# A change to a kernel

A Trainium2 kernel in raw Bass. Each change is traced through the code before it is run; then its result is given, and at the end why.

## The inputs

From the reference program:

~~~python
D_MODEL = 2048
BATCH = 1
SEQ = 256
DEPTH = 1
CHUNK = 64
N_MEM = 256
N_BRANCH = 3
D_CONV = D_MODEL // 2
CONV_WIDTH = 31
ATTN_HEAD_DIM = 64
D_ATTN = D_MODEL // 2
N_ATTN_HEADS = D_ATTN // ATTN_HEAD_DIM
LEFT_CHUNKS = 8
BAND = LEFT_CHUNKS + 1
MAX_REL = 256
N_MEM_HEADS = 4
D_MEM = D_MODEL // 2
MEM_HEAD_DIM = D_MEM // N_MEM_HEADS
D_FF = ((8 * D_MODEL // 3 + 255) // 256) * 256
FFN_CONV_WIDTH = 3
D_IN = 2 * D_CONV + 3 * D_ATTN + D_MEM + N_BRANCH * D_MODEL
SPLITS = (2 * D_CONV, 2 * D_CONV + 3 * D_ATTN, 2 * D_CONV + 3 * D_ATTN + D_MEM)
EPS = 1e-6
NEG_INF = -1e30
HEAD_DIM = 64
N_MIXERS = 4
HEADS_PER_MIXER = 8
GROUP_WIDTH = HEADS_PER_MIXER * HEAD_DIM
MIX_WIDTH = N_MIXERS * GROUP_WIDTH
N_HEADS_TOTAL = N_MIXERS * HEADS_PER_MIXER
SCALE = HEAD_DIM ** -0.5
REL_BUCKETS = 32
REL_MAX_DIST = 2048
DILATED_CONFIGS = ((128, 1), (512, 4), (2048, 16))
SWA_WINDOW = 128
SWA_KV_HEADS = 2
MOBA_BLOCK = 256
MOBA_TOPK = 3
NSA_KV_HEADS = 2
NSA_CMP_BLOCK = 32
def setup_inputs(seed=0):
    out = dict(first_inputs(seed))
    for name, value in second_inputs(seed + 1).items():
        if name != "x":
            out[name + "_2"] = value
    return out
def setup_inputs(seed=0):
    import zlib
    import numpy as np
    out = dict(_drawn_inputs(seed))
    spreads = {}
    factors = {'mem_norm_g': 7.987,
     'gate_b': 2.787,
     'conv_b': 2.804,
     'conv_ln_b': 5.496,
     'rel_bias': 4.691,
     'ffn_conv_b': 2.709,
     'norm1_g_2': 8.0,
     'norm2_g_2': 3.362,
     'nsa_pe_k_2': 8.0,
     'nsa_cmp_w1_k_2': 2.932,
     'nsa_cmp_w2_k_2': 2.779,
     'sinks_2': 64.0,
     'mix_norm_g_2': 8.0,
     'final_g_2': 7.968}
    for name, (base, spread) in spreads.items():
        noise = np.random.default_rng([zlib.crc32(name.encode()), seed]).standard_normal(out[name].shape)
        drawn = base * np.exp(spread * noise) if base else spread * noise
        out[name] = __import__('jax').numpy.asarray(drawn.astype(out[name].dtype))
    for name, factor in factors.items():
        out[name] = (out[name] * factor).astype(out[name].dtype)
    return out
~~~

## The kernel

This version passes the check below. Parts that the changes do not touch are left out, as marked.

~~~python
from contextlib import ExitStack, contextmanager
import numpy as np
import concourse.bass as bass
from concourse import mybir
F32 = mybir.dt.float32
F32R = mybir.dt.float32r
U32 = mybir.dt.uint32
ALU = mybir.AluOpType
ACT = mybir.ActivationFunctionType
AX = mybir.AxisListType
P = 128
S = 256
D = 2048
DC = D // P
# ... lines 15 to 19 left out
FC = DFF // P
G1 = FC // 4
# ... lines 22 to 26 left out
SPL = 4
AHEAD = SPL - 1
# ... lines 29 to 72 left out
class Tile:
    def __init__(self, k, i=None, n=0, body=None):
        self.k, self.i, self.n, self.body = k, i, n, k if body is None else body
    def __add__(self, m):
        return Tile(self.k + m, self.i, self.n, self.body)
    def plus(self, value, slope):
        return value if self.i is None else value + slope * self.i
    def count(self):
        return self.plus(self.k + 1, self.n)
    def emptied(self, who):
        if self.i is None:
            return OWN[:max(self.k + 1, 0)].count(who)
        each = OWN[self.body:self.body + self.n].count(who)
        if each == 0:
            return OWN[:self.k + 1 + self.n].count(who)
        return OWN[:self.k + 1 + self.n].count(who) - each + each * self.i
class Tally:
# ... lines 90 to 98 left out
    def loop(self, i, per, rounds):
        self.i, self.per, began = i, per, self.n
        yield
        assert self.n - began == per, (self.n - began, per)
        self.i, self.n = None, began + per * rounds
def wait(eng, sem, value):
    if not isinstance(value, int) or value > 0:
        eng.wait_ge(sem, value)
# ... lines 107 to 133 left out
Q2, K2, V2 = 0, 16, 48
# ... lines 135 to 152 left out
    out, at = [], 0
    for kind, _, c in SECOND:
        out.append(at)
        at = at if (kind == "quad" and c < 3) or (kind == "three" and c < 2) else 1 - at
# ... lines 157 to 181 left out
NORMS = [("mem", 16), ("x", 16), ("lnmean", 8), ("lnvar", 8), ("ffn", 16), ("final", 16),
         ("norm1", 16), ("mixb", 4), ("mixd", 4), ("mixa", 4), ("mixc", 4), ("norm2", 16), ("final2", 16)]
NORM_AT = {n: k for k, (n, _) in enumerate(NORMS)}
# ... lines 185 to 189 left out
RUN = ["mem", "x", "ffn", "final", "norm2", "final2"]
# ... lines 191 to 205 left out
ADA_FIRST = 6
ADA_EACH = 9
def ada_place(k):
    return None if k % 4 == 3 else k - k // 4
def build(nc, tiles, ada_tiles, x_d, mem_d, params_d, crow_d, rel_rev, onehot_d, maskrow_d, ident_d,
          cmpmask_d, tab_d, sinks_d, rbias_d, router_d, gd_d, w2_d, pe_d, grp_d, tri_d, out, fbias_d):
    with ExitStack() as ctx:
# ... lines 213 to 223 left out
        w_hi = sb("w_hi", [P, SPL, 2048], F32R)
        w_lo = sb("w_lo", [P, SPL, 2048], F32R)
        a_both = sb("a_both", [P, 2, DC, S], F32R)
        a_hi, a_lo = a_both[:, 0, :, :], a_both[:, 1, :, :]
        h_hi = sb("h_hi", [P, 4, S], F32R)
        h_lo = sb("h_lo", [P, 4, S], F32R)
        par = sb("par", [P, NPAR])
        ones = sb("ones", [P, P])
# ... lines 232 to 235 left out
        mod = sb("mod", [P, 96])
        scale1 = sb("scale1", [P, DC])
        scale2 = sb("scale2", [P, DC])
        ada_acc = sb("ada_acc", [P, ADA_EACH])
        gain1 = sb("gain1", [P, DC])
# ... lines 241 to 243 left out
        psT = ps("psT", [P, 2, 1024])
        psY = ps("psY", [P, 4, 512])
        psS = psY[:, 0:2, :]
        psP = psY[:, 2, :]
        psO = psY[:, 3, :]
        psN = psO[:, 0:S]
# ... lines 250 to 252 left out
        hi_done, lo_done, used = sem("tile_hi_done"), sem("tile_lo_done"), sem("tile_multiplied")
        emptied = {"A": sem("sums_emptied_act"), "D": sem("sums_emptied_dve")}
        L = {n: sem(f"loaded_{n}") for n in
             ("par", "par_mem", "mem0", "mem1", "mem2", "mem3", "x", "x_again", "ident", "tables", "sinks", "cmp", "gd", "router", "crow")}
        names = ["ones_set", "squares_ready", "sums_part", "variance_ready", "std_ready", "normed_ready",
# ... lines 258 to 264 stand in the diff
                 "tokens_turned", "tokens_copied", "perms_ready", "perms_turned", "rows_ready", "perms_copied",
                 "rows_copied", "gathered", "window_hi", "window_lo", "expert_silu", "expert_hidden",
                 "expert_turned", "expert_down", "group_out", "output_stored", "final_ready", "masks_set", "c_act",
                 "mean_sums", "lanes_added", "ffn_lower", "ffn_y", "gates_half", "lower_copied", "lower_pairs", "gated_product", "gate_done", "glu_done", "wo_added", "pool_step", "last_squares", "gain_squares", "gain_lanes",
                 "gain_last_squares", "gain_sums", "rstd_ready", "normed_pairs", "tail_chunk",
                 "carried", "pre_ready", "rstd_columns", "rstd_columns_copied", "conv_lane", "centred_lane", "first_hi", "first_lo"]
        W = {n: sem(n) for n in names}
# ... lines 272 to 274 left out
        def pc(name, j=None, n=1):
            at, width = PCOL[name]
            if j is None:
                return par[:, at:at + width]
            return par[:, at + j:at + j + n] if isinstance(j, int) else par[:, bass.ds(j + at, n)]
        def chunks(a, n):
            return pool[:, a:a + n, :]
        def flat(a, n):
            return pool[:, a:a + n, :].rearrange("p c s -> p (c s)")
# ... lines 284 to 291 left out
        H = 32
        ADA, CROW = (0, 8, 62), 52
        US, YS, HF = 20, 25, 48
        LANE, GAIN_SQ, FINAL_LANE, GAIN_LANE = 72, 62, 70, 71
        VAR2, RSTD2 = 16, 17
        PRE = 0
# ... lines 298 to 300 left out
        ROWS = 72
# ... lines 302 to 336 left out
        def _(sp):
            def load_tile(t):
                wait(sp, lo_done, (t + -RAW).count())
# ... lines 340 to 344 left out
            def load_bias(units, u, at, scratch):
# ... lines 346 to 348 left out
                wait(sp, W["max_ready"], at + u - 1)
# ... lines 350 to 366 left out
            for g in range(4):
                sp.dma_start(chunks(MEMX + 4 * g, 4), mem_d[:, 4 * g:4 * g + 4, :]).then_inc(L[f"mem{g}"], 16)
# ... lines 369 to 381 left out
            def load_ada(j, slot, i=None):
                if i is None:
                    wait(sp, W["ada_done"], j - 2)
                else:
                    sp.wait_ge(W["ada_done"], i * ADA_EACH + (j - 2))
# ... lines 387 to 412 left out
            def load_expert(at, e, part):
                s, j = EXPERTS[e]
                for k in range(4):
                    t = Tile(at + k)
                    wait(sp, lo_done, (t + -RAW).count())
# ... lines 418 to 425 left out
            for p in range(8):
                sp.wait_ge(W["final_ready"], p + 1)
                sp.dma_start(out[:, 2 * p:2 * p + 2, :], chunks(PRE + 2 * p, 2)).then_inc(W["output_stored"], 16)
            sp.wait_ge(W["output_stored"], 128)
        @block.scalar
        def _(act):
            def split(t):
                if t.i is None and t.k >= NT:
                    return
                wait(act, used, (t + -SPL).count())
                act.wait_ge(landed[t.k % RAW], t.plus(16 * (t.k // RAW + (t.k % RAW > 1)), 16 * (t.n // RAW)))
                nc.scalar.activation(w_hi[:, t.k % SPL, :], raw[:, t.k % RAW, :], ACT.Copy).then_inc(hi_done, 1)
# ... lines 438 to 479 left out
            def square(name, g, src, sq=SQ):
                at = SQ_AT[name] + g
                wait(act, W["sums_part"], at - 1)
                nc.scalar.activation(chunks(sq + 4 * (at % 2), 4), (cv[:, 4 * g:4 * g + 4, :] if name == "lnvar" else chunks(src + 4 * g, 4)),
                                     ACT.Square).then_inc(W["squares_ready"], 1)
            def group_squares(name, g, src, sq):
                if g == 0:
                    wait(act, W["sums_part"], SQ_AT[name])
                if g == 2:
                    act.wait_ge(W["lanes_added"], 3 * RUN.index(name) + 1)
                nc.scalar.activation(chunks(sq + 4 * (g % 2), 4), chunks(src + 4 * g, 4), ACT.Square)\
                    .then_inc(W["squares_ready"], 1)
            def last_square(name, c, src, sq):
                if c == 0:
                    act.wait_ge(W["lanes_added"], 3 * RUN.index(name) + 2)
# ... lines 495 to 505 left out
            def pair_waits(name, c):
                act.wait_ge(W["normed_pairs"], 8 * FAST.index(name) + c // 2 + 1)
            def hi_pairs(name, src):
                for c in range(0, DC, 2):
                    pair_waits(name, c)
                    nc.scalar.activation(a_hi[:, c:c + 2, :], chunks(src + c, 2), ACT.Copy).then_inc(W["act_hi_ready"], 2)
# ... lines 512 to 516 left out
            def std(name):
                act.wait_ge(W["variance_ready"], NORM_AT[name] + 1)
# ... lines 519 to 526 left out
            def attend(units, at, scratch, ticks=None):
                n = len(units)
                for u in range(n + 3) if ticks is None else ticks:
                    if u >= 3:
# ... lines 531 to 533 left out
                        wait(act, W["pv_ready"], at + v - 1)
# ... lines 535 to 574 left out
            for k in range(HC):
# ... lines 576 to 579 left out
                if k == 1:
                    act.dma_start(chunks(X, DC), x_d).then_inc(L["x"], 16)
# ... lines 582 to 613 left out
            for n in range(2 * HC):
# ... lines 615 to 619 left out
                nc.scalar.activation(pool[:, GLU + n % 4, :], lower_sums(t), ACT.Copy).then_inc(W["lower_copied"], 1)
# ... lines 621 to 631 left out
            for n in range(3 * DC):
# ... lines 633 to 639 left out
                nc.scalar.activation(pool[:, gate_slot(n), :], lower_sums(t), ACT.Copy).then_inc(W["lower_copied"], 1)
# ... lines 641 to 645 left out
            def lower_pair(name, k):
# ... lines 647 to 650 left out
                wait(act, W["gated_product"], n - 1)
# ... lines 652 to 687 left out
            for k in range(DC):
                split(Tile(BASE["wo"] + k) + AHEAD)
                act.wait_ge(emptied["D"], OWN[:BASE["wo"] + k + 1].count("D"))
                if k >= 12:
                    last_square("ffn", k - 12, H, SQ)
                elif k % 4 == 3:
                    group_squares("ffn", k // 4, H, SQ)
                nc.scalar.activation(pool[:, PRE + k, :], pool[:, H + k, :], ACT.Identity, bias=zero,
# ... lines 696 to 698 left out
            hi_pairs("ffn", PRE)
            def up_lower(t, k, g, half):
                act.wait_ge(W["pairs_read"], 4 * g + (2 * half + k // 2 + 1))
                act.wait_ge(used, (t + k).count())
                nc.scalar.activation(us[:, k, 2:2 + S], psT[:, (t + k).k % 2, S:2 * S], ACT.Copy).then_inc(W["ffn_lower"], 1)
# ... lines 704 to 708 left out
            def up_silu(k, g, half):
                act.wait_ge(W["taps_done"], 8 * g + (4 * half + k + 1))
                nc.scalar.activation(pool[:, YS + k, :], pool[:, YS + k, :], ACT.Silu).then_inc(W["silu_done"], 1)
            def hidden_hi(t, g):
                act.wait_ge(W["pairs_read"], 4 * g + 6)
                act.wait_ge(used, t.count())
                nc.scalar.activation(h_hi[:, :, :], chunks(HF, 4), ACT.Copy).then_inc(W["hidden_hi"], 1)
            def ffn_groups():
                b = BASE["ffn"]
                for n in range(8):
                    half, k = n // 4, n % 4
                    t = Tile(b + 4 * half)
                    split(t + k + AHEAD)
                    up_lower(t, k, 0, half)
# ... lines 723 to 733 stand in the diff
                            up_silu(3, i, 1)
                        elif n in (2, 4):
                            up_silu(n - 1, i + 1, 0)
                        elif n == 10:
                            up_silu(1, i + 1, 1)
# ... lines 739 to 747 stand in the diff
                    if k < 3:
                        split(Tile(b + 12 * G1 - 4 + k) + AHEAD)
                        act.wait_ge(emptied["D"], OWN[:b + 12 * G1 - 3 + k].count("D"))
                        if k == 2:
                            for c in range(4):
                                gain_square(k, c)
                        group_squares("final", k, H, US)
# ... lines 755 to 757 left out
                        continue
                    for c in range(4):
                        if c < 3:
                            act.wait_ge(W["tail_chunk"], c + 1)
                        else:
                            act.wait_ge(emptied["D"], OWN[:b + 12 * G1].count("D"))
                        last_square("final", c, H, US)
# ... lines 765 to 768 left out
            act.wait_ge(W["variance_ready"], NORM_AT["norm1"] + 1)
            nc.scalar.activation(pool[:, VAR2, :], pool[:, VAR2, :], ACT.Sqrt, bias=zero, scale=1.0 / D)\
                .then_inc(W["std_ready"], 1)
            std("final")
            split(Tile(BASE["two"] + 2))
            act.wait_ge(used, BASE["two"])
            hi_shifted("norm1", PRE, mod[:, 0:16])
            act.wait_ge(W["bias_rows_copied"], 1)
            act.dma_start(fbias_d, flat(ROWS, 2)[0:32, :].unsqueeze(1).to_broadcast([32, P, 512]))\
                .then_inc(W["bias_rows_stored"], 16)
            act.wait_ge(L["gd"], 16)
            hflat = h_hi[:, :, :].rearrange("p c s -> p (c s)")
            nc.scalar.activation(hflat[:, 0:384], flat(GDRAW, 2)[:, 0:384], ACT.Copy).then_inc(W["gd_hi"], 1)
            def mix_squares(m):
# ... lines 783 to 785 left out
                nc.scalar.activation(chunks(SQM, 4), chunks(Q2 + MIX_Q[m], 4), ACT.Square)\
                    .then_inc(W["squares_ready"], 1)
            def mix_hi(m):
# ... lines 789 to 791 left out
                for c in range(4):
                    act.wait_ge(W["normed_ready"], PRE_AT[name] + c + 1)
                    dst = h_hi[:, c, :] if m == "b" else a_hi[:, 4 * "dac".index(m) + c, :]
                    nc.scalar.activation(dst, pool[:, q + c, :], ACT.Copy).then_inc(W["act_hi_ready"], 1)
            def cmp_hi(r):
# ... lines 797 to 799 left out
                nc.scalar.activation(hflat[:, 512:992], flat(KP, 2)[:, 0:480], ACT.Copy).then_inc(W["cmp_hi"], 1)
            for n, (kind, dest, x) in enumerate(SECOND):
# ... lines 802 to 828 left out
                elif kind == "rows":
# ... lines 830 to 835 left out
                    else:
                        nc.scalar.activation(pool[:, dest, :], sums, ACT.Copy, scale=x).then_inc(emptied["A"], 1)
# ... lines 838 to 845 left out
            nc.scalar.activation(hflat[:, 0:256], flat(RRAW, 1)[:, 0:256], ACT.Copy).then_inc(W["router_hi"], 1)
# ... lines 847 to 861 left out
            nc.scalar.activation(ident_r[:, :], ident[:, :], ACT.Copy).then_inc(W["ident_r_set"], 1)
# ... lines 863 to 875 left out
            nc.scalar.activation(cs, pairs[:, 3 * S:3 * S + 12], ACT.Copy).then_inc(W["perms_copied"], 1)
# ... lines 877 to 879 left out
            def expert_silu(e):
                s, j = EXPERTS[e]
                act.wait_ge(used, gate_at(e) + 4)
                wait(act, W["expert_hidden"], e)
# ... lines 884 to 888 left out
            def expert_hi(e):
# ... lines 890 to 898 left out
                ins.then_inc(W["hidden_hi"], 1)
            def window_hi(s):
                for b in range(4):
                    act.wait_ge(W["gathered"], 4 * s - 3 + b)
                    nc.scalar.activation(xw_hi[:, 4 * b:4 * b + 4, :].rearrange("p c s -> p (c s)"), psY[:, b, :],
                                         ACT.Copy).then_inc(W["window_hi"], 1)
# ... lines 905 to 941 left out
        def _(pe):
            def idle_products(n, into=None):
                for _ in range(n):
                    nc.tensor.matmul(psS[:, 1, 0:P] if into is None else into, ones[:, :], ones[:, :],
                                     start=True, stop=True)
            def begin(t):
                pe.wait_ge(lo_done, t.count())
                for who in "AD":
                    wait(pe, emptied[who], (t + -2).emptied(who))
            def three(ps_out, w, x_hi, x_lo, k, first, last):
                slot = w.k % SPL
                wh, wl = w_hi[:, slot, k * P:k * P + P], w_lo[:, slot, k * P:k * P + P]
# ... lines 954 to 959 left out
            def both(dst, w, a, k, first, last):
                slot = w.k % SPL
                wh, wl = w_hi[:, slot, k * P:k * P + P], w_lo[:, slot, k * P:k * P + P]
# ... lines 963 to 1008 left out
            def token_major(t):
                begin(t)
                slot = t.k % SPL
                for tt in range(2):
                    dst = psT[:, t.k % 2, tt * P:tt * P + P]
                    for k in range(DC):
                        xh, xl = a_hi[:, k, tt * P:tt * P + P], a_lo[:, k, tt * P:tt * P + P]
                        wh, wl = w_hi[:, slot, k * P:k * P + P], w_lo[:, slot, k * P:k * P + P]
# ... lines 1017 to 1020 left out
            def quad_part(t, j, s):
                pe.wait_ge(lo_done, (t + j).count())
                if j == 0:
                    for who in "AD":
                        wait(pe, emptied[who], (t + (-5 if s else -2)).emptied(who))
                slot = (t + j).k % SPL
                for i in range(4):
                    k = 4 * j + i
                    for tt in range(2):
                        dst = psT[:, s, tt * 512:tt * 512 + 512]
                        xh, xl = a_hi[:, k, tt * P:tt * P + P], a_lo[:, k, tt * P:tt * P + P]
                        wh, wl = w_hi[:, slot, 512 * i:512 * i + 512], w_lo[:, slot, 512 * i:512 * i + 512]
# ... lines 1033 to 1074 left out
            def run_lane(name, lane, into=psN, start=True):
                wait(pe, W["variance_ready"], NORM_AT[name])
                pe.wait_ge(W["lanes_added"], 3 * RUN.index(name) + 3)
                nc.tensor.matmul(into, ones[:, :], pool[:, lane, :], start=start, stop=False)
            def run_last(name, c, sq, into=psN):
                pe.wait_ge(W["last_squares"], 4 * RUN.index(name) + c + 1)
# ... lines 1081 to 1088 left out
            def norm(name, sq=SQ, into=psN):
                wait(pe, W["variance_ready"], NORM_AT[name])
# ... lines 1091 to 1094 left out
            def attend(units, at, scratch, q0, k0, v0, outs, ticks=None):
                n = len(units)
                for u in range(n + 4) if ticks is None else ticks:
                    if u < n:
                        unit, slot = units[u], (at + u) % 2
                        mem = u >= 2 and units[u - 2]["kind"] == "mem"
                        wait(pe, W["exp_ready"] if mem else W["max_ready"], at + u - 1)
# ... lines 1102 to 1116 left out
                    if 3 <= u < n + 3:
# ... lines 1118 to 1120 left out
                        wait(pe, W["probs_copied"], at + v)
# ... lines 1122 to 1131 left out
                    if u >= 4:
# ... lines 1133 to 1136 left out
                        if part in (None, 0):
                            wait(pe, W["head_out"], outs + outs_before(units, v))
# ... lines 1139 to 1188 left out
            pe.wait_ge(W["variance_ready"], 2)
# ... lines 1190 to 1213 left out
            nc.tensor.matmul(psN, ones[:, :], var[:, :], start=True, stop=True).then_inc(W["mean_sums"], 1)
            for k in range(4, HC):
                half_width(Tile(BASE["ya"] + k), 0)
            for k in range(HC):
                half_width(Tile(BASE["ym"] + k), 8, None if k else "om")
                if k == 1:
                    pe.wait_ge(W["variance_ready"], NORM_AT["lnvar"])
                    pe.wait_ge(W["centred_lane"], 1)
                    nc.tensor.matmul(psN, ones[:, :], pool[:, SQLN, :], start=True, stop=True).then_inc(W["sums_part"], 2)
# ... lines 1223 to 1226 left out
            with pe.Fori(0, 2) as i:
                for k in range(4):
                    wide_major(Tile(BASE["wo"] + 4 + k, i, 4), 8)
            for k in range(4):
                wide_major(Tile(BASE["wo"] + 12 + k), 8)
                if k == 1:
                    run_lane("ffn", LANE)
# ... lines 1234 to 1236 left out
            idle_products(14)
            def ffn_groups():
                b = BASE["ffn"]
                begin(Tile(b))
                begin(Tile(b + 1))
# ... lines 1242 to 1249 left out
                with pe.Fori(0, G1 - 1) as i:
                    t = Tile(b + 8, i, 12)
                    for k in range(4):
                        wide_major(t + k)
                    pe.wait_ge(W["hidden_lo"], i + 1)
                    for k in range(4):
# ... lines 1256 to 1268 stand in the diff
                for c in range(4):
# ... lines 1270 to 1277 stand in the diff
                last.then_inc(W["gain_sums"], 1)
                idle_products(14)
            ffn_groups()
            hh = h_hi[:, :, :].rearrange("p c s -> p (c s)")
            hl = h_lo[:, :, :].rearrange("p c s -> p (c s)")
            def narrow(n, fresh=None, part=range(DC)):
                for k in part:
                    chunk_split(fresh, k)
                    wh, wl = hh[:, k * n:k * n + n], hl[:, k * n:k * n + n]
                    nc.tensor.matmul(psO[0:n, 0:S], wh, a_hi[:, k, :], start=k == 0, stop=False)
                    nc.tensor.matmul(psO[0:n, 0:S], wh, a_lo[:, k, :], start=False, stop=False)
                    last = nc.tensor.matmul(psO[0:n, 0:S], wl, a_hi[:, k, :], start=False, stop=k == DC - 1)
# ... lines 1290 to 1295 left out
            def gelu_turned(r):
                pe.wait_ge(W["cmp_gelu"], 2 * r + 2)
                nc.tensor.transpose(psP[:, P:P + 2 * NCMP], c_g, ident[0:2 * NCMP, 0:2 * NCMP])\
                    .then_inc(W["cmp_gelu_turned"], 1)
            def cmp_out(r):
                pe.wait_ge(W["cmp_gelu_copied"], r + 1)
                if r == 0:
                    nc.tensor.matmul(psP[:, 0:2 * NCMP], flat(28, 1)[:, 0:P], c_gt, start=True, stop=True)\
# ... lines 1304 to 1306 left out
                for j in range(2):
                    last = nc.tensor.matmul(psP[0:NCMP, 64 * j:64 * j + 64], c_gt[:, NCMP * j:NCMP * j + NCMP],
                                            flat(28, 1)[:, P:P + 64], start=True, stop=True)
                last.then_inc(W["cmp_out"], 1)
            def second_half(n, half):
# ... lines 1312 to 1314 left out
                if n == 3 and half == 0:
                    idle_products(9)
# ... lines 1317 to 1330 left out
                elif kind == "cmp":
                    pe.wait_ge(W["cmp_lo"], what + 1)
                    for k in range(8 * half, 8 * half + 8):
# ... lines 1334 to 1336 left out
                        wh, wl = w_hi[:, t.k % SPL, k * P:k * P + P], w_lo[:, t.k % SPL, k * P:k * P + P]
# ... lines 1338 to 1348 left out
                else:
                    tt = half
                    for kk in range(DC):
# ... lines 1352 to 1362 left out
                        wh, wl = w_hi[:, t.k % SPL, at:at + right - left], w_lo[:, t.k % SPL, at:at + right - left]
# ... lines 1364 to 1368 left out
            def second_ticks(n, half):
                for m in "bdac":
                    if n == MIX_STEP[m] + 1 and half == 0:
                        pe.wait_ge(W["variance_ready"], NORM_AT["mix" + m] + 1)
# ... lines 1373 to 1376 left out
            def mix_sums(m):
# ... lines 1378 to 1380 left out
                pe.wait_ge(W["variance_ready"], NORM_AT[name])
# ... lines 1382 to 1385 left out
            for n in range(len(SECOND)):
# ... lines 1387 to 1394 left out
                if n == 7:
                    pe.wait_ge(W["gd_lo"], 1)
                    pe.wait_ge(W["variance_ready"], NORM_AT["norm1"] + 1)
# ... lines 1398 to 1409 left out
            pe.wait_ge(W["variance_ready"], NORM_AT["norm2"] + 1)
            pe.wait_ge(W["ident_r_set"], 1)
            def turned_tokens(n):
                wait(pe, W["tokens_copied"], n - 3)
# ... lines 1414 to 1463 left out
            def big_part(t, part, j):
                for n in range(4):
                    dst = psT[:, part, S * n:S * n + S]
                    for i in range(4):
                        k = 4 * j + i
                        wh, wl = weights(t, 512 * i + P * n, P)
# ... lines 1470 to 1473 left out
            def window_part(t, part, j, half):
                dst = psT[:, part, 512 * half:512 * half + 512]
                for i in range(4):
                    k = 4 * j + i
                    wh, wl = weights(t, 512 * i, 512)
# ... lines 1479 to 1482 left out
            def expert_part(e, part, k):
# ... lines 1484 to 1486 left out
                if k == 0:
                    wait(pe, W["expert_hidden"] if part else W["expert_silu"], e)
# ... lines 1489 to 1501 left out
            def window_down(e, n):
# ... lines 1503 to 1505 left out
                if n == 0:
                    pe.wait_ge(W["hidden_lo"], G1 + e + 1)
                    pe.wait_ge(W["expert_down"], 4 * s)
                for c in range(4):
                    wh, wl = weights(t, 512 * c, 512)
# ... lines 1511 to 1515 left out
            def big_down(e, n):
# ... lines 1517 to 1519 left out
                if n == 0:
                    wait(pe, W["group_out"], 4 * j)
                    if e == NE - 1:
                        idle_products(12, psY[:, 3, 0:P])
                    pe.wait_ge(W["hidden_lo"], G1 + e + 1)
                    pe.wait_ge(W["window_lo"], 4 * min(j + 1, 3))
                else:
                    wait(pe, W["expert_down"], 4 * j + n - 1)
                for c in range(4):
                    dst = psY[:, 2 * (n % 2) + c // 2, S * (c % 2):S * (c % 2) + S]
                    for k in range(4):
                        wh, wl = weights(t, 512 * k + P * c, P)
# ... lines 1532 to 1569 left out
        def _(dve):
            step = Tally(W["dve_step"])
            def link(ins):
                dve.wait_ge(step.sem, step.add(ins))
            def lo(t):
                if t.i is None and t.k >= NT:
                    return
                dve.wait_ge(hi_done, t.count())
                nc.vector.tensor_tensor(w_lo[:, t.k % SPL, :], raw[:, t.k % RAW, :],
                                        w_hi[:, t.k % SPL, :].bitcast(F32), ALU.subtract).then_inc(lo_done, 1)
# ... lines 1580 to 1595 left out
            def root_both():
                dve.wait_ge(W["gain_sums"], 1)
                nc.vector.tensor_scalar(var[:, :], psN, 1.0 / D, EPS, ALU.mult, ALU.add)\
                    .then_inc(W["variance_ready"], 1)
                dve.wait_ge(W["variance_ready"], NORM_AT["final"] + 1)
                nc.vector.scalar_tensor_tensor(pool[:, VAR2, :], var[:, :], EPS * D, psM, ALU.mult, ALU.add)\
                    .then_inc(W["variance_ready"], 1)
                dve.wait_ge(W["std_ready"], NORM_AT["final"])
# ... lines 1604 to 1632 left out
            def attend(units, at, scratch, q0, ticks=None):
                n = len(units)
                for u in range(n + 4) if ticks is None else ticks:
                    if u < n:
                        unit, slot = units[u], (at + u) % 2
                        dve.wait_ge(W["scores_ready"], at + u + 1)
                        wait(dve, W["probs_transposed"], at + u - 3)
# ... lines 1640 to 1696 left out
            nc.vector.memset(ones[:, :], 1.0).then_inc(W["ones_set"], 1)
# ... lines 1698 to 1738 left out
            for k in range(HC):
# ... lines 1740 to 1745 left out
                if k == 7:
                    dve.wait_ge(W["rstd_columns"], 1)
                    nc.vector.tensor_copy(rcol, psP[:, 0:2]).then_inc(W["rstd_columns_copied"], 1)
# ... lines 1749 to 1802 left out
            for i in range(4):
                for k in range(12):
                    n = 12 * i + k
                    t = Tile(BASE["gates"] + n)
                    for j, tap in taps[len(taps) * k // 12:len(taps) * (k + 1) // 12]:
# ... lines 1808 to 1810 left out
                        if tap == 0:
                            wait(dve, W["conv_done"], c)
# ... lines 1813 to 1850 left out
            nc.vector.tensor_scalar(rstd[:, :], psN, 1.0 / HALF, None, ALU.mult).then_inc(W["variance_ready"], 1)
            dve.wait_ge(W["variance_ready"], NORM_AT["lnmean"] + 1)
# ... lines 1853 to 1869 left out
            with dve.Fori(0, DC // 4) as i:
                for k in range(4):
                    t = Tile(BASE["wo"] + k, i, 4)
                    dve.wait_ge(used, t.count())
                    h = pool[:, bass.ds(4 * i + (H + k), 1), :]
# ... lines 1875 to 1877 left out
                    lo(t + AHEAD)
# ... lines 1879 to 1881 left out
            by_pairs("ffn", PRE, rstd[:, :])
            nc.vector.memset(us[:, :, 0:2], 0.0).then_inc(W["pairs_read"], 2)
            def ada_dot(n, i=None):
                slot = n % 3
                if i is None:
                    dve.wait_ge(ada_landed[slot], 16 * (n // 3 + 1))
                else:
                    dve.wait_ge(ada_landed[slot], i * (16 * ADA_EACH // 3) + 16 * ((ADA_FIRST + n) // 3 + 1))
                buf = flat(ADA[slot], 8)
                nc.vector.tensor_tensor_reduce(out=buf, in0=buf, in1=flat(CROW, 8), scale=1.0, scalar=0.0,
                                               op0=ALU.mult, op1=ALU.add, accum_out=ada_acc[:, n:n + 1])\
# ... lines 1893 to 1899 stand in the diff
                u = us[:, k, 2:2 + S]
                nc.vector.tensor_tensor(u, psT[:, (t + k).k % 2, 0:S], u, ALU.add).then_inc(emptied["D"], 1)
            def up_taps(k, g, half):
                f = 8 * g + (4 * half + k)
                dve.wait_ge(W["ffn_y"], 8 * g + (4 * half + k + 1))
# ... lines 1905 to 1908 left out
            def up_pair(k, g, half):
                dve.wait_ge(W["silu_done"], 4 * g + (2 * half + k // 2 + 1))
                nc.vector.tensor_tensor(pool[:, HF + 2 * half + k // 2, :], pool[:, YS + k, :], pool[:, YS + k - 1, :], ALU.mult)\
                    .then_inc(W["pairs_read"], 1)
            def add_down(t, k):
                dve.wait_ge(used, (t + k).count())
                a = flat(H + 4 * k, 4)
                nc.vector.tensor_tensor(a, psT[:, (t + k).k % 2, :], a, ALU.add).then_inc(emptied["D"], 1)
            def hidden_lo(g):
                dve.wait_ge(W["hidden_hi"], g + 1)
                nc.vector.tensor_tensor(h_lo[:, :, :], chunks(HF, 4), h_hi[:, :, :].bitcast(F32), ALU.subtract)\
                    .then_inc(W["hidden_lo"], 1)
                dve.wait_ge(W["hidden_lo"], g + 1)
            def ffn_groups():
                b = BASE["ffn"]
                for n in range(8):
                    if n >= 8 - ADA_FIRST:
                        ada_dot(n - (8 - ADA_FIRST))
                    if n:
                        up_taps((n - 1) % 4, 0, (n - 1) // 4)
                    if n in (3, 5, 7):
                        up_pair((n - 2) % 4, 0, (n - 2) // 4)
# ... lines 1931 to 1939 stand in the diff
                            if n == 0:
                                up_taps(3, i, 1)
                            elif n <= 4:
                                up_taps(n - 1, i + 1, 0)
                            elif n >= 9:
                                up_taps(n - 9, i + 1, 1)
                            if n == 1:
                                up_pair(3, i, 1)
                            elif n in (3, 5):
                                up_pair(n - 2, i + 1, 0)
                            elif n == 11:
# ... lines 1951 to 1978 stand in the diff
                        for c in range(4):
                            h = pool[:, H + 12 + c, :]
                            ins = nc.vector.tensor_tensor(h, psT[:, t.k % 2, c * S:c * S + S], h, ALU.add)
# ... lines 1982 to 1990 stand in the diff
            by_pairs("norm1", PRE, pool[:, RSTD2, :], bias=mod[:, 0:16])
            lo(Tile(BASE["two"] + 2))
            dve.wait_ge(W["gd_hi"], 1)
            hl = h_lo[:, :, :].rearrange("p c s -> p (c s)")
            hh = h_hi[:, :, :].rearrange("p c s -> p (c s)").bitcast(F32)
            nc.vector.tensor_tensor(hl[:, 0:384], flat(GDRAW, 2)[:, 0:384], hh[:, 0:384], ALU.subtract)\
                .then_inc(W["gd_lo"], 1)
            def cmp_in(r):
                wait(dve, W["cmp_lo"], r)
                src = pool[:, V2 + 8 if r else K2 + 9, :]
                into = flat(KP, 2)[:, 0:480].rearrange("p (c n) -> p c n", c=DC)
                for j in range(2):
                    rows = src[64 * j:64 * j + 64, :].rearrange("p (m c q) -> p q c m", c=8, q=2)
                    for q in range(2):
                        for a in range(2):
                            pe_r = flat(29, 1)[64 * j:64 * j + 64, 32 * r + 16 * a:32 * r + 16 * a + 16]
                            ins = nc.vector.tensor_tensor(
                                into[64 * q:64 * q + 64, 8 * a:8 * a + 8, NCMP * j:NCMP * j + NCMP],
                                rows[:, q, :, a:a + NCMP],
                                pe_r.rearrange("p (c q) -> p q c", q=2)[:, q, :].unsqueeze(2).to_broadcast([64, 8, NCMP]),
                                ALU.add)
                ins.then_inc(W["cmp_in"], 1)
            def cmp_lo(r):
                dve.wait_ge(W["cmp_hi"], r + 1)
                nc.vector.tensor_tensor(hl[:, 512:992], flat(KP, 2)[:, 0:480], hh[:, 512:992], ALU.subtract)\
# ... lines 2016 to 2028 left out
            def gelu_copied(r):
                dve.wait_ge(W["cmp_gelu_turned"], r + 1)
                nc.vector.tensor_copy(c_gt, psP[:, P:P + 2 * NCMP]).then_inc(W["cmp_gelu_copied"], 1)
# ... lines 2032 to 2043 left out
            def mix_variance(m):
                name = "mix" + m
                dve.wait_ge(W["sums_part"], SQ_AT[name] + 1)
                nc.vector.tensor_scalar(var[:, :], psM, 2.0 / HALF, EPS, ALU.mult, ALU.add)\
                    .then_inc(W["variance_ready"], 1)
            def mix_normed(m):
                name, q = "mix" + m, Q2 + MIX_Q[m]
                dve.wait_ge(W["std_ready"], NORM_AT[name])
# ... lines 2052 to 2062 left out
            for n, (kind, what, x) in enumerate(SECOND):
# ... lines 2064 to 2075 left out
                if n == 11:
                    dve.wait_ge(W["std_ready"], NORM_AT["norm1"])
                    nc.vector.reciprocal(rstd[:, :], var[:, :]).then_inc(W["rstd_ready"], 1)
                    dve.wait_ge(W["rstd_ready"], ROOT_AT["final"] + 1)
# ... lines 2080 to 2200 left out
            def expert_lo(e):
                s, j = EXPERTS[e]
                dve.wait_ge(W["hidden_hi"], G1 + e + 1)
# ... lines 2204 to 2208 left out
                ins.then_inc(W["hidden_lo"], 1)
            def window_lo(s):
                for b in range(4):
                    dve.wait_ge(W["window_hi"], 4 * s - 3 + b)
                    nc.vector.tensor_tensor(xw_lo[:, 4 * b:4 * b + 4, :].rearrange("p c s -> p (c s)"), psY[:, b, :],
                                            xw_hi[:, 4 * b:4 * b + 4, :].rearrange("p c s -> p (c s)").bitcast(F32),
                                            ALU.subtract).then_inc(W["window_lo"], 1)
# ... lines 2216 to 2255 left out
        def _(pl):
# ... lines 2257 to 2265 left out
            step = Tally(W["pool_step"])
            def link(ins):
                pl.wait_ge(step.sem, step.add(ins))
            def lane_group(g, sq, lane, sem):
# ... lines 2270 to 2275 left out
                pl.wait_ge(W[sem], (3 * RUN.index(LANES[sem]) if sem == "lanes_added" else 0) + g)
# ... lines 2277 to 2401 left out
    part = [two[:, o[n]:o[n + 1]] for n in range(17)]
# ... lines 2403 to 2463 left out
~~~

## The check

Each version is built for the chip and then run in the instruction-level simulator with its race detector on. The run must end, and the outputs must be finite and agree with the reference within bounds. A version can fail by a data race, a semaphore race, a deadlock, NaN or inf, wrong values, a read of memory that it has not written, or a refusal by the build. The simulator fills memory that was never written with NaN and refuses most reads of bytes that still belong to an earlier tile.

## Change 1, to the kernel above

~~~diff
--- before.py
+++ after.py
@@ -258,7 +258,7 @@
                  "act_hi_ready", "act_lo_ready", "scores_ready", "max_ready", "exp_ready", "recip_ready",
                  "probs_ready", "probs_transposed", "probs_copied", "pv_ready", "head_out", "centered",
                  "conv_in", "conv_done", "dve_step", "merged_ready", "taps_done",
-                 "silu_done", "pairs_read", "hidden_hi", "hidden_lo", "ada_done", "bias_rows", "bias_rows_copied",
+                 "silu_done", "pairs_read", "hidden_hi", "hidden_lo", "last_hidden_hi", "last_hidden_lo", "ada_done", "bias_rows", "bias_rows_copied",
                  "bias_rows_stored", "gd_hi", "gd_lo", "gd_sums", "gd_sigmoid", "gd_turned", "gd_ready", "cmp_in", "cmp_hi", "cmp_lo",
                  "cmp_gelu", "cmp_tanh", "cmp_gelu_turned", "cmp_gelu_copied", "cmp_out", "cmp_ready", "cv_silu", "router_hi",
                  "router_lo", "router_sums", "router_sigmoid", "router_turned", "one_hot", "group_counts", "group_ids", "ident_r_set",
@@ -723,11 +723,16 @@
                     if n in (2, 4, 6):
                         up_silu((n - 1) % 4, 0, (n - 1) // 4)
                     up_last_tap(t, k, 0, half)
-                with act.Fori(0, G1 - 1) as i:
+                def ffn_group(i, b8, last):
                     for n in range(12):
-                        t, k = Tile(b + 8 + 4 * (n // 4), i, 12, b + 8), n % 4
+                        t, k = b8 + 4 * (n // 4), n % 4
                         half = 0 if n < 4 else 1
                         split(t + k + AHEAD)
+                        if last and n == 11:
+                            act.wait_ge(W["pairs_read"], 4 * G1 + 1)
+                            act.wait_ge(used, (b8 + 7).count())
+                            nc.scalar.activation(h_hi[:, 0:3, :], chunks(HF, 3), ACT.Copy)\
+                                .then_inc(W["last_hidden_hi"], 1)
                         if n // 4 != 1:
                             up_lower(t, k, i + 1, half)
                         if n == 0:
@@ -739,9 +744,13 @@
                         if n // 4 != 1:
                             up_last_tap(t, k, i + 1, half)
                         if n == 1:
-                            hidden_hi(Tile(b + 7, i, 12, b + 8), i)
+                            hidden_hi(b8 + -1, i)
+                with act.Fori(0, G1 - 2) as i:
+                    ffn_group(i, Tile(b + 8, i, 12, b + 8), False)
+                ffn_group(G1 - 2, Tile(b + 8 + 12 * (G1 - 2)), True)
                 up_silu(3, G1 - 1, 1)
-                hidden_hi(Tile(b + 12 * G1 - 5), G1 - 1)
+                act.wait_ge(W["pairs_read"], 4 * G1 + 2)
+                nc.scalar.activation(h_hi[:, 3, :], pool[:, HF + 3, :], ACT.Copy).then_inc(W["hidden_hi"], 1)
                 act.wait_ge(W["ada_done"], 96)
                 nc.scalar.activation(warm_root, zero, ACT.Sqrt)
                 for k in range(4):
@@ -1256,13 +1265,25 @@
                         down(t + 4 + k)
                     for k in range(4):
                         wide_major(t + 8 + k)
-                idle_products(8)
+                t = Tile(b + 12 * G1 - 4)
+                begin(t)
+                pe.wait_ge(W["last_hidden_lo"], 1)
+                for part in (range(3), range(3, 4)):
+                    if 3 in part:
+                        pe.wait_ge(W["hidden_lo"], G1)
+                    for n in range(4):
+                        for k in part:
+                            slot, at = t.k % SPL, (4 * n + k) * P
+                            wh, wl = w_hi[:, slot, at:at + P], w_lo[:, slot, at:at + P]
+                            dst = psT[:, t.k % 2, n * S:n * S + S]
+                            nc.tensor.matmul(dst, wh, h_hi[:, k, :], start=k == 0 and n % 2 == 0, stop=False)
+                            nc.tensor.matmul(dst, wh, h_lo[:, k, :], start=False, stop=False)
+                            last = nc.tensor.matmul(dst, wl, h_hi[:, k, :], start=False, stop=k == 3 and n % 2 == 1)
+                last.then_inc(used, 1)
                 pe.wait_ge(L["tables"], 48)
                 nc.tensor.matmul(psP[0:32, :], flat(Q2, 1)[0:32, 0:32], flat(Q2 + 1, 2)[0:32, :], start=True, stop=True)\
                     .then_inc(W["bias_rows"], 1)
-                idle_products(6)
-                pe.wait_ge(W["hidden_lo"], G1)
-                for k in range(4):
+                for k in range(1, 4):
                     down(Tile(b + 12 * G1 - 4 + k))
                 idle_products(6)
                 pe.wait_ge(W["gain_squares"], 3)
@@ -1270,8 +1291,11 @@
                     nc.tensor.matmul(psM, ones[:, :], pool[:, GAIN_SQ + c, :], start=c == 0, stop=False)
                 pe.wait_ge(W["gain_lanes"], 2)
                 nc.tensor.matmul(psM, ones[:, :], pool[:, GAIN_LANE, :], start=False, stop=False)
-                run_lane("final", FINAL_LANE, start=False)
+                wait(pe, W["variance_ready"], NORM_AT["final"])
                 for c in range(4):
+                    if c == 3:
+                        pe.wait_ge(W["lanes_added"], 3 * RUN.index("final") + 3)
+                        nc.tensor.matmul(psN, ones[:, :], pool[:, FINAL_LANE, :], start=False, stop=False)
                     run_last("final", c, US)
                     pe.wait_ge(W["gain_last_squares"], c + 1)
                     last = nc.tensor.matmul(psM, ones[:, :], pool[:, GAIN_SQ + 4 + c, :], start=False, stop=c == 3)
@@ -1893,7 +1917,9 @@
                     .then_inc(W["ada_done"], 1)
             def ada_keep(n, i=None):
                 dve.wait_ge(W["ada_done"], n if i is None else i * ADA_EACH + (ADA_FIRST + n))
-                dst = mod[:, 0:n] if i is None else mod[:, bass.ds(i * ADA_EACH + ADA_FIRST, n)]
+                dst = mod[:, 0:n] if i is None else \
+                    mod[:, i * ADA_EACH + ADA_FIRST:i * ADA_EACH + ADA_FIRST + n] if isinstance(i, int) else \
+                    mod[:, bass.ds(i * ADA_EACH + ADA_FIRST, n)]
                 link(nc.vector.tensor_copy(dst, ada_acc[:, 0:n]))
             def up_add(t, k, g, half):
                 dve.wait_ge(W["ffn_lower"], 8 * g + (4 * half + k + 1))
@@ -1931,9 +1957,7 @@
                     lo(Tile(b + n) + AHEAD)
                     up_add(Tile(b + 4 * (n // 4)), n % 4, 0, n // 4)
                 ada_keep(ADA_FIRST)
-                with dve.Fori(0, G1 - 1) as i:
-                    with step.loop(i, 9, G1 - 1):
-                        t = Tile(b + 8, i, 12)
+                def ffn_group(i, t, last):
                         for n in range(12):
                             if ada_place(n) is not None:
                                 ada_dot(ada_place(n), i)
@@ -1951,28 +1975,48 @@
                                 up_pair(1, i + 1, 1)
                             if n == 2:
                                 hidden_lo(i)
-                            lo(t + n + AHEAD)
+                            if last and n == 11:
+                                dve.wait_ge(W["last_hidden_hi"], 1)
+                                nc.vector.tensor_tensor(h_lo[:, 0:3, :], chunks(HF, 3), h_hi[:, 0:3, :].bitcast(F32),
+                                                        ALU.subtract).then_inc(W["last_hidden_lo"], 1)
+                            else:
+                                lo(t + n + AHEAD)
                             if n // 4 == 1:
                                 add_down(t + 4, n - 4)
                             else:
                                 up_add(t + 4 * (n // 4), n % 4, i + 1, n // 8)
-                        ada_keep(ADA_EACH, i)
+                        if not last:
+                            ada_keep(ADA_EACH, i)
+                with dve.Fori(0, G1 - 2) as i:
+                    with step.loop(i, 9, G1 - 2):
+                        ffn_group(i, Tile(b + 8, i, 12), False)
+                ffn_group(G1 - 2, Tile(b + 8 + 12 * (G1 - 2)), True)
                 up_taps(3, G1 - 1, 1)
                 up_pair(3, G1 - 1, 1)
-                hidden_lo(G1 - 1)
+                dve.wait_ge(W["hidden_hi"], G1)
+                nc.vector.tensor_tensor(h_lo[:, 3, :], pool[:, HF + 3, :], h_hi[:, 3, :].bitcast(F32), ALU.subtract)\
+                    .then_inc(W["hidden_lo"], 1)
+                lo(Tile(b + 12 * G1 - 5) + AHEAD)
+                ada_keep(ADA_EACH, G1 - 2)
                 link(nc.vector.tensor_tensor(mod[:, :], mod[:, :], pc("ada_b"), ALU.add))
                 nc.vector.scalar_tensor_tensor(scale1[:, :], mod[:, 16:32], 1.0, pc("norm1_g"), ALU.add, ALU.mult)
                 link(nc.vector.scalar_tensor_tensor(scale2[:, :], mod[:, 64:80], 1.0, pc("norm2_g"), ALU.add, ALU.mult))
                 link(nc.vector.tensor_tensor(gain1[:, :], scale1[:, :], pc("final_norm_g"), ALU.mult))
-                dve.wait_ge(W["bias_rows"], 1)
-                nc.vector.tensor_tensor(flat(ROWS, 2)[0:32, :], psP[0:32, :], flat(Q2 + 3, 2)[0:32, :], ALU.add)\
-                    .then_inc(W["bias_rows_copied"], 1)
-                dve.wait_ge(W["bias_rows_copied"], 1)
+                def bias_rows():
+                    dve.wait_ge(W["bias_rows"], 1)
+                    nc.vector.tensor_tensor(flat(ROWS, 2)[0:32, :], psP[0:32, :], flat(Q2 + 3, 2)[0:32, :], ALU.add)\
+                        .then_inc(W["bias_rows_copied"], 1)
+                    dve.wait_ge(W["bias_rows_copied"], 1)
                 for k in range(4):
                     t = Tile(b + 12 * G1 - 4 + k)
                     if k < 3:
-                        lo(t + AHEAD)
+                        if k < 2:
+                            lo(t + AHEAD)
                         add_down(t + -k, k)
+                        if k == 0:
+                            bias_rows()
+                        if k == 2:
+                            continue
                         dve.wait_ge(emptied["D"], OWN[:t.k + 1].count("D"))
                     else:
                         dve.wait_ge(used, t.count())
@@ -1982,9 +2026,12 @@
                             ins.then_inc(W["tail_chunk"] if c < 3 else emptied["D"], 1)
                         dve.wait_ge(W["tail_chunk"], 3)
                         dve.wait_ge(emptied["D"], OWN[:t.k + 1].count("D"))
-                    ins = nc.vector.tensor_tensor(chunks(PRE + 4 * k, 4), chunks(H + 4 * k, 4),
-                                                  gain1[:, 4 * k:4 * k + 4].unsqueeze(2).to_broadcast([P, 4, S]), ALU.mult)
+                    for g in (2, 3) if k == 3 else (k,):
+                        ins = nc.vector.tensor_tensor(chunks(PRE + 4 * g, 4), chunks(H + 4 * g, 4),
+                                                      gain1[:, 4 * g:4 * g + 4].unsqueeze(2).to_broadcast([P, 4, S]),
+                                                      ALU.mult)
                 link(ins)
+                lo(Tile(b + 12 * G1 - 2) + AHEAD)
             dve.wait_ge(W["c_act"], 1)
             ffn_groups()
             root_both()
~~~

### Trace

1. The diff, hunk by hunk.
- Names: semaphores `last_hidden_hi` and `last_hidden_lo` are added.
- ACT: the FFN loop body becomes `ffn_group`, run G1-2 times in `Fori` and once unrolled. At n == 11 of the last round, `h_hi[:, 0:3, :]` is written early. `h_hi[:, 3, :]` follows with `hidden_hi`.
- PE: the first last-group down tile (b+12·G1-4) is written inline, k 0..2 before k 3, into `psT`. The bias product into `psP` moves after it. `FINAL_LANE` is multiplied at c == 3.
- DVE: `ada_keep` accepts an int. The loop is split the same way, and `h_lo[:, 0:3, :]` comes early. Three `lo` calls and the last `ada_keep` move. `bias_rows` moves after `add_down` of k 0. The PRE product of group 2 moves into k 3.

2. Numbers. D_FF = 5632, so FC = 44 and G1 = 11. Prologue tiles are b..b+7. Rounds i = 0..9 start at b+8+12i, and the last downs are b+128..b+131. The unrolled round is `Tile(b + 8 + 12 * (G1 - 2))` = b+116, the same tiles as i = 9. ACT and DVE now loop i = 0..8 and then take 9. PE keeps 10 rounds. The loops are per engine and meet through counts only. For i = 0, `b8 + -1` is `Tile(b+7, i, 12, b+8)`, identical to the old operand. For i = 9 it is b+115, which equals b+7+108.

3. Does integer i break the counts? `used` and `lo_done` come from `plus`, which gives the same number. The `emptied` branch for i None counts `OWN` directly. Helpers already take int g in the prologue (`up_add(..., 0, ...)`) and after the loop (`up_taps(3, G1 - 1, 1)`). `ada_dot(n, 9)` waits 9·48 + 16·((6+n)//3+1), all int. `step.loop(i, 9, G1 - 2)` still sees `ada_keep` in each of its rounds, so the assertion of 9 holds. Afterwards n is began + 81 and the last round counts plainly.

4. Early hidden on ACT, n == 11, i = 9. `split` takes b+130 and needs `used` b+127, that is tile b+126. Then `pairs_read` ≥ 4·11+1 = 45. The memset gives 2, groups 0..9 give 40, and three pairs of group 10 make 45. The third is DVE's `up_pair(1, i + 1, 1)` at n == 11. It waits `silu_done` 43, which ACT issues at n == 10. Before it, `up_taps(2, 10, 1)` needs `ffn_y` 87; the writer of `ffn_y` is left out, but ACT's `up_last_tap` at n == 10 precedes. Nothing in that chain needs ACT's n == 11, so no cycle is visible.

5. Is `h_hi` still being read? Group 9's downs are b+120..b+123. `used` ≥ `(b8 + 7).count()` = b+124 covers them. DVE's `h_lo[:, 0:3, :]` follows `last_hidden_hi`, so it inherits that order. DVE also reads HF chunks it has just written. The Trainium skill's Vector engine page says the DRAIN does not make a same-engine read after write safe. Here ACT waited for 45 before raising `last_hidden_hi`, so the pair's completion is established.

6. The rest of the hidden. DVE `up_add` at n = 11 waits `ffn_lower` 88, which needs `used` b+128, already reachable. Then come `up_taps(3)`, `silu_done` 44 and `up_pair(3)`, giving `pairs_read` 46 = 4·11+2. ACT writes chunk 3 and raises `hidden_hi` to 11. DVE waits 11 and raises `hidden_lo` to 11. The expert waits at G1+e+1 keep their base. The dropped self-wait on `hidden_lo` guarded later DVE use. PE waits that count before its `used`, and DVE waits `used` in `add_down`, so the order returns.

7. PE tile b+128. `begin` needs `lo_done` b+129, reached by DVE's `lo` at n = 9, and the emptying of b+126. `last_hidden_lo` and `hidden_lo` 11 need nothing from PE beyond tile b+127. Do ACT's reads of tile b+127 collide? They use the other `psT` slot, 4 KiB or two banks away.

8. Accumulation across parts. Each bank holds two n of 256 fp32. `start=k == 0 and n % 2 == 0` fires at n 0 and n 2 on the k = 0 `h_hi` product. The skill's PSUM page says that clears the whole bank's bits on the written quadrants. n 1 then overwrites on its first product and accumulates afterwards. Part two never starts, so both halves add k = 3. `stop` falls on the last product of each bank. The weight offset `(4 * n + k) * P` has to equal that of `down`, whose body is left out.

9. `lo` order. The last round runs to b+129 at n = 10. Then `lo(Tile(b + 12 * G1 - 5) + AHEAD)` is b+130, k 0 gives b+131, k 1 gives b+132, and the final one gives b+133. BASE["two"]+2 follows. The order is unbroken and no tile is doubled.
- PE's b+130 needs `lo_done` b+131, met before `add_down` of k 0. b+131 needs the `lo` of k 0.
- ACT `split(b+132)` needs `used` b+129 and comes after emptied k 0. DVE does `add_down(0)` before `lo(b+132)`, so both proceed.
- `split(b+133)` needs `used` b+130 and does not need DVE's k = 2 `lo`.

10. Bias tables. Q2 = 0 puts them in pool 0..4, where PRE = 0 is also written. Can the PRE product of k 0 overwrite them? `bias_rows()` runs before it and waits for the PE product reading 0..2. It then reads 3..4 itself and waits `bias_rows_copied`. The overwrite is ordered. PE raises `bias_rows` after b+128 with only `L["tables"]` in front. The lines for that load are left out. DVE reaches `lo` b+131 without PE's bias product, at least as far as before, so SP loses no progress.

11. Modulation. `ada_keep(ADA_EACH, 9)` waits 81+15 = 96 and writes `mod[:, 87:96]`, and `link` precedes the bias add. `gain1` is linked before `add_down` of k 0. Dots write `ada_acc` only in places 0..8, all before the copy.

12. Group 2 of PRE. `continue` at k 2 skips the product. At k 3 DVE waits `tail_chunk` 3 and emptied through b+131, which also covers `add_down(2)`. Then g 2 and 3 are written and linked. Does ACT's `gain_square(2, c)` read PRE? Its body is left out. At that point the printed ACT wait is `emptied["D"]` through b+130, which DVE raised before the old product too, so no printed wait tied it to that product. `final_norm_g` used chunk by chunk on H fits.

13. Sums. The first `psN` product is now `run_last` c 0. The old `run_lane(..., start=False)` relied on the `psM` start clearing the shared bank, and that start still comes first. `FINAL_LANE` keeps its `lanes_added` wait and lands before c 3's last product. `variance_ready` is still waited.

14. Weighing. No cycle or unordered access appears in the printed lines. The riskiest new access is the early write of `h_hi[:, 0:3, :]` under the previous downs, closed by `act.wait_ge(used, (b8 + 7).count())`. The PRE overwrite of the bias tables is closed by `bias_rows()` standing before it. The remaining risk is the left-out weight layout of `down`, and small omissions in ACT and SP lines. The forecast is a pass.

Verdict before the run: it passes the check (chance of passing: 87 in 100).

### Result

The version passed the check. It also gave the right result on a Trainium2 chip.

## Why change 1 passed

A near version failed with a data race:

~~~text
RaceCondition: Single-core race (core 0)
WRITE(pool) without proper synchronization with prior op READ(pool) which is PE instruction #9866, but this WRITE is only synchronized with PE instructions through #9865.
Prior Instruction I-10686 :  PE Matmult wait:S[loaded_tables]>=48 out=[dt.float32@psY_set+1024:[[2048, 32], [1, 512]]] in=[dt.float32@pool_set+256:[[19200, 32], [1, 512]], dt.float32@pool_set:[[19200, 32], [1, 32]]] start_tensor_calc=True stop_tensor_calc=True tile_size=(32, 32) tile_position=(0, 0)  update:S[bias_rows]++1
[cut]
~~~

From that version to this one:

~~~diff
--- before.py
+++ after.py
@@ -2010,10 +2010,10 @@
                 for k in range(4):
                     t = Tile(b + 12 * G1 - 4 + k)
-                    if k == 1:
-                        bias_rows()
                     if k < 3:
                         if k < 2:
                             lo(t + AHEAD)
                         add_down(t + -k, k)
+                        if k == 0:
+                            bias_rows()
                         if k == 2:
                             continue
~~~

The tightest place is the bias tables. With `Q2` = 0 the PE product reads pool chunks 0 to 2, and the DVE add in `bias_rows()` reads chunks 3 and 4. The product into `chunks(PRE + 4 * g, 4)` with g = 0 writes chunks 0 to 3, since `PRE = 0`. This change puts the PE bias product after tile b+128, so `add_down` of k 0 no longer implies that it has run.

The line that orders the two is `if k == 0:` with `bias_rows()`. Its `dve.wait_ge(W["bias_rows"], 1)` waits for the PE read, and `bias_rows_copied` closes DVE's own read, both before the first PRE write.

The near version called `bias_rows()` only at k == 1, after the k 0 product. The message shows this: a WRITE(pool) is ordered with PE only through #9865, while the Matmult #9866, which reads `pool_set` and `pool_set+256` and updates `bias_rows`, is still open. The message does not name the writer. The lines that differ make it likely the k 0 PRE product on DVE. The deciding rule, that a write over read bytes must be ordered after the reader, is the message's. The placement comes from the code.

The trace in hindsight. The forecast was right. Step 10 decided it: it asked whether the k 0 product overwrites the tables and closed on `bias_rows()`, which the near version's race confirms. Step 14 ranks the early `h_hi` write above it; no run shows that access failing.

Step 1 is false: "Three `lo` calls and the last `ada_keep` move". Two move, b+130 from n == 11 and b+133 from k 2; k 0 and k 1 keep theirs.

Step 13 rests on an unprinted `psM` address, step 12 on the left-out `gain_square`, step 8 on the layout in `down`, step 10 on the left-out load of the tables and step 4 on the writer of `ffn_y`. The pass, with the right result on a chip, settles those doubts for this version.

To carry over. When a product that reads shared pool chunks is moved later on PE, check that the wait on its semaphore stands before the first DVE write to those chunks; a wait on an earlier tile's `used` no longer covers it.
